# A change to a kernel

A Trainium2 kernel in raw Bass. Each change is traced through the code before it is run; then its result is given, and at the end why.

## The inputs

From the reference program:

~~~python
D_MODEL = 1024
BATCH = 1
SEQ = 256
DEPTH = 2
N_EVEN = (DEPTH + 1) // 2
N_ODD = DEPTH // 2
D_FF = 2816
RMS_EPS = 1e-6
ROPE_THETA = 10000.0
GLA_HEADS = 4
GLA_DK = 64
GLA_DV = 128
GLA_GATE_RANK = 16
GLA_GATE_TAU = 16.0
GLA_CHUNK = 64
POOL_WINDOWS = (2, 4, 8, 16)
POOL_GROUPS = 4
POOL_GROUP_DIM = 128
POOL_DIM = POOL_GROUPS * POOL_GROUP_DIM
ATT_HEADS = 8
ATT_KV_HEADS = 2
ATT_HEAD_DIM = 128
IDX_HEADS = 4
IDX_DIM = 64
TOPK_MAX = 256
Q_BLOCK = 128
EVEN_SIZES = (GLA_HEADS * GLA_DK, GLA_HEADS * GLA_DK, GLA_HEADS * GLA_DV, GLA_HEADS * GLA_DV, GLA_GATE_RANK, POOL_DIM)
EVEN_IN = sum(EVEN_SIZES)
EVEN_SPLITS = tuple(int(s) for s in np.cumsum(EVEN_SIZES)[:-1])
EVEN_MIX = GLA_HEADS * GLA_DV + POOL_DIM
ODD_SIZES = (ATT_HEADS * ATT_HEAD_DIM, ATT_KV_HEADS * ATT_HEAD_DIM, ATT_KV_HEADS * ATT_HEAD_DIM, IDX_HEADS * IDX_DIM, IDX_DIM, IDX_HEADS)
ODD_IN = sum(ODD_SIZES)
ODD_SPLITS = tuple(int(s) for s in np.cumsum(ODD_SIZES)[:-1])
DEPTH_2 = 1
def setup_inputs(seed=0):
    out = dict(first_inputs(seed))
    for name, value in second_inputs(seed + 1).items():
        if name != "x":
            out[name + "_2"] = value
    return out
def setup_inputs(seed=0):
    import zlib
    import numpy as np
    out = dict(_drawn_inputs(seed))
    spreads = {}
    factors = {'ffn2_norm': 3.265,
     'gla_out_norm': 3.535,
     'pool_scale': 2.679,
     'ffn1_norm_2': 6.562,
     'mix_norm_2': 8.0,
     'mla_q_lat_norm_2': 8.0,
     'mla_kv_lat_norm_2': 8.0,
     'mla_q_nope_gain_2': 8.0,
     'mla_q_rope_gain_2': 8.0,
     'mla_k_nope_gain_2': 8.0,
     'mla_k_rope_gain_2': 8.0,
     'fox_q_gain_2': 8.0,
     'fox_k_gain_2': 8.0,
     'b_gate_2': 37.188,
     'ffn2_norm_2': 7.416}
    for name, (base, spread) in spreads.items():
        noise = np.random.default_rng([zlib.crc32(name.encode()), seed]).standard_normal(out[name].shape)
        drawn = base * np.exp(spread * noise) if base else spread * noise
        out[name] = __import__('jax').numpy.asarray(drawn.astype(out[name].dtype))
    for name, factor in factors.items():
        out[name] = (out[name] * factor).astype(out[name].dtype)
    return out
~~~

## The kernel

This version passes the check below. Parts that the changes do not touch are left out, as marked.

~~~python
from contextlib import ExitStack
import numpy as np
import concourse.bass as bass
from concourse import mybir
ALU = mybir.AluOpType
ACT = mybir.ActivationFunctionType
AX = mybir.AxisListType.X
F32 = mybir.dt.float32
F32R = mybir.dt.float32r
I32 = mybir.dt.int32
D = 1024
FF = 2816
EPS = 1e-6
# ... lines 14 to 52 left out
class Signal:
    def __init__(self, sem, step=1):
        self.sem, self.step, self.count, self.at, self.known = sem, step, 0, {}, False
    def mark(self, *names):
        self.count += self.step
        for n in names:
            assert self.at.get(n) == (self.count if self.known else None), n
            self.at[n] = self.count
        return self.sem
    def __getitem__(self, name):
        return self.sem, (self.at[name] if self.known else 0)
    def now(self):
        return self.sem, self.count
# ... lines 66 to 70 left out
    def wait_ge(self, sem, value):
        if self.seen.get(sem.name, 0) < value:
            self.seen[sem.name] = value
            self.e.wait_ge(sem, value)
# ... lines 75 to 123 left out
def program(nc, T, out):
    with ExitStack() as ctx:
        def sb(name, shape, dt=F32, c=ctx):
            return c.enter_context(nc.sbuf_tensor(name, shape, dt))
        def signal(name, step=1):
            return Signal(ctx.enter_context(nc.semaphore(name)), step)
        ps = ctx.enter_context(nc.psum_tensor("ps", [128, 8, 512], F32))
        s_raw = [signal(f"s_raw{i}", 16) for i in range(RAW)]
        s_first = [signal(f"s_first{j}", 16) for j in range(4)]
        s_xp = [signal(f"s_x0{j}", 16) for j in range(4)]
        s_x1 = signal("s_x1", 16)
        s_const = signal("s_const", 16)
        s_rows = signal("s_rows", 16)
        s_mix = signal("s_mix", 16)
        s_gate = signal("s_gate", 16)
        s_pos = signal("s_pos", 16)
        s_out = signal("s_out", 16)
        s_hi = signal("s_hi")
        s_lo = signal("s_lo")
        s_mm = signal("s_mm")
        s_turn = signal("s_turn")
        s_act = signal("s_act")
        s_dve = signal("s_dve")
        s_pool = signal("s_pool")
        signals = s_raw + s_first + s_xp + [s_x1, s_const, s_rows, s_mix, s_gate, s_pos, s_out,
                                           s_hi, s_lo, s_mm, s_turn, s_act, s_dve, s_pool]
        raw = sb("raw", [128, RAW, 2048])
        whi = sb("whi", [128, SPLIT, 2048], F32R)
        wlo = sb("wlo", [128, SPLIT, 2048], F32R)
        X = sb("X", [128, 2, D])
        XT = Turned(sb("xt_hi", [128, 8, 256], F32R), sb("xt_lo", [128, 8, 256], F32R))
        YT = Turned(sb("yt_hi", [128, 8, 256], F32R), sb("yt_lo", [128, 8, 256], F32R))
        ident = sb("ident", [128, 128])
        early = ctx.enter_context(ExitStack())
        G = sb("G", [128, 128])
        junk = sb("junk", [128, 512])
        ssq = sb("ssq", [128, 2, 2])
# ... lines 161 to 166 stand in the diff
        ssum = sb("ssum", [128, 2])
        causal = sb("causal", [128, 2, 256])
        trig = sb("trig", [128, 2, 3, 80])
        def col_jobs(name, w, K, ranges, act, key):
            return [Job(f"{name}{i}", w, full_blocks(K), [r] if isinstance(r, tuple) else r, act, key)
                    for i, r in enumerate(ranges)]
        wi1, wo1, wi2, wo2 = (T[n] for n in ("ffn1_wi", "ffn1_wo", "ffn2_wi", "ffn2_wo"))
        a1 = Ffn("a1", "in", wi1[0], 0, wi1[0], FF, wo1[0], XT)
        a2 = Ffn("a2", "gla", wi2[0], 0, wi2[0], FF, wo2[0], XT)
        b1 = Ffn("b1", "a2", wi1[1], 0, wi1[1], FF, wo1[1], XT)
        b2 = Ffn("b2", "dsa", wi2[1], 0, wi2[1], FF, wo2[1], XT)
        c1 = Ffn("c1", "b2", T["ffn1_w_gate_2"][0], 0, T["ffn1_w_up_2"][0], 0, T["ffn1_w_down_2"][0], XT)
        c2 = Ffn("c2", "mla", T["ffn2_w_gate_2"][0], 0, T["ffn2_w_up_2"][0], 0, T["ffn2_w_down_2"][0], XT)
        ga, gqk, gu, gv, gg = col_jobs("gla", T["even_w_in"][0], D,
                                       [(1536, 16), (0, 512), (1552, 512), (512, 512), (1024, 512)], XT, ("xt", "a1"))
        g_out = col_jobs("gla_out", T["even_w_out"][0], D, [(0, 512), (512, 512)], YT, ("yt", "gla"))
        for j in g_out:
            j.blocks = [(512, 4, 128), (0, 4, 128)]
        di, dk, dq0, dq1, dv = col_jobs("dsa", T["odd_w_in"][0], D,
                                        [(1536, 324), (1024, 256), (0, 512), (512, 512), (1280, 256)], XT, ("xt", "b1"))
        d_out = col_jobs("dsa_out", T["odd_w_out"][0], D, [(0, 512), (512, 512)], YT, ("yt", "dsa"))
        lat, fq, fk, fv, *gate2 = col_jobs("mla", T["w_in_2"][0], D, [[(0, 352), (1888, 8)], (352, 512), (864, 512), (1376, 512)]
                                           + [(1896 + 512 * i, 512) for i in range(4)], XT, ("xt", "c1"))
        qb = [Job(f"qb{i}", T["mla_w_qb_2"][0], [(0, 2, (128, 64))], [c], YT, ("yt", "lat")) for i, c in enumerate([(0, 512), (512, 256)])]
        kvb = [Job(f"kvb{i}", T["mla_w_kvb_2"][0], [(0, 1, 128)], [(512 * i, 512)], YT, ("yt", "lat"), 2) for i in range(2)]
        bm = col_jobs("bm", T["w_branch_mla_2"][0], 512, [(0, 512), (512, 512)], YT, ("yt", "mla"))
        bf = col_jobs("bf", T["w_branch_fox_2"][0], 512, [(0, 512), (512, 512)], YT, ("yt", "fox"))
        for j in bf:
            j.k_off = 4
        c_out = col_jobs("c_out", T["w_o_2"][0], D, [(0, 512), (512, 512)], XT, ("xt", "mixed"))
        def together(a, b):
            return [(a, 0), (b, 0), (a, 1), (b, 1)]
        plan = (a1.order() + together(ga, gqk) + both(gu) + both(gv) + both(gg) + together(*g_out)
                + a2.order() + b1.order()
                + together(di, dk) + both(dq0) + both(dq1) + both(dv) + together(*d_out)
                + b2.order() + c1.order()
                + together(lat, fq) + both(fk) + [(fv, 0), (qb[0], 0), (fv, 1), (qb[1], 0)]
# ... lines 204 to 238 left out
        for name, src, n in gain_rows:
# ... lines 240 to 261 left out
        class Attention:
            def __init__(self, name, room, second=None):
# ... lines 264 to 271 left out
                self.P1 = room(name + "P1", [128, 4, 128])
# ... lines 273 to 319 left out
            room2 = [sb("d_tmp3", [128, 512], F32, sc), sb("d_tmp4", [128, 512], F32, sc)]
            wi = sb("d_wi", [128, 2, 4], F32, sc)
            QIT = sb("d_qit", [64, 4, 256], F32, sc)
            KIT = sb("d_kit", [64, 256], F32, sc)
            R1 = sb("d_r", [128, 4, 256], F32, sc)
            R0 = sb("d_r0", [128, 4, 128], F32, sc)
            I2 = sb("d_i2", [128, 2, 256], F32, sc)
            I3 = sb("d_i3", [128, 2, 256], F32, sc)
            m8 = sb("d_m8", [128, 2, 8], F32, sc)
            bias = sb("d_bias", [128, 2, 256], F32, sc)
            dQT = sb("d_qt", [128, 8, 256], F32, sc)
            dKT = sb("d_kt", [128, 2, 256], F32, sc)
            dat = Attention("d_", lambda n, s: sb(n, s, F32, sc))
        fin = ctx.enter_context(ExitStack())
        final_gain = sb("final_gain", [128, D], F32, fin)
        with ExitStack() as sc:
            b2.room(lambda *a: sb(*a, c=sc))
        with ExitStack() as sc:
            c1.room(lambda *a: sb(*a, c=sc))
        fin.close()
        with ExitStack() as sc:
            LAT = sb("m_lat", [128, 2, 360], F32, sc)
            SG = sb("m_sg", [128, 2, 2048], F32, sc)
            QF = sb("m_qf", [128, 2, 768], F32, sc)
            KVF = sb("m_kvf", [128, 2, 1024], F32, sc)
            FQ = sb("m_fq", [128, 2, 512], F32, sc)
            FK = sb("m_fk", [128, 2, 512], F32, sc)
            FV = sb("m_fv", [128, 2, 512], F32, sc)
            mQT = sb("m_qt", [96, 8, 256], F32, sc)
            mKT = sb("m_kt", [96, 8, 256], F32, sc)
            sq = sb("m_sq", [128, 512], F32, sc)
            KR = sb("m_kr", [128, 2, 96], F32, sc)
            FT = sb("m_ft", [128, 2, 80], F32, sc)
            C = sb("m_c", [80, 3, 256], F32, sc)
            fc = sb("m_fc", [80, 18], F32, sc)
            rope_gain = sb("m_rg", [128, 2, 32], F32, sc)
# ... lines 356 to 364 stand in the diff
            cos, sin, nsin = (bc(trig[:, tt, i, f0:f0 + step * (f - 1) + 1:step], 1, heads) for i in range(3))
            a, b = (s[:, 0:heads * 2 * f].rearrange("p (h b f) -> p h b f", h=heads, b=2) for s in spare)
            return a, b, [(b[:, :, 0, :], x[:, :, 1, :], nsin), (a[:, :, 0, :], x[:, :, 0, :], cos),
                          (b[:, :, 1, :], x[:, :, 0, :], sin), (a[:, :, 1, :], x[:, :, 1, :], cos)]
        def head_views(buf, w, lo, hi):
            return [buf[:, tt, 0:8 * w].rearrange("p (h n) -> p h n", h=8)[:, :, lo:hi] for tt in range(2)]
        norm_views = {"fq": head_views(FQ, 64, 0, 64), "fk": head_views(FK, 64, 0, 64),
                      "q": head_views(QF, 96, 0, 64) + head_views(QF, 96, 64, 96), "k": head_views(KVF, 128, 0, 64)}
        norm_room = [junk, sq]
        before_norm = {"fq": None, "fk": "fq", "q": "fk", "k": "q"}
        before_rs = {"in": None, "a1": "in", "gla": "a1", "a2": "gla", "b1": "a2", "dsa": "b1", "b2": "dsa",
                     "fin": "b2", "c1": "fin", "mla": "c1"}
        def sync(e):
            q = Waits(e)
            def load(v):
                job, i = plan[v]
                k0, nk, nr = job.blocks[i]
                s = s_raw[v % RAW]
                if v >= RAW:
                    q.wait_ge(*s_lo[v - RAW, "all"])
                if isinstance(nr, tuple):
                    (c0, wd), = job.cols
                    for j, n in enumerate(nr):
                        e.dma_start(raw[0:n, v % RAW, j * wd:(j + 1) * wd], job.w[k0 + 128 * j:k0 + 128 * j + n, c0:c0 + wd]).then_inc(
                            s.mark((v, j), *([v] if j == len(nr) - 1 else [])), 16)
                    return
                slot = raw[0:nr, v % RAW, 0:nk * job.width].rearrange("p (k n) -> p k n", k=nk)
                at = 0
                for c0, n, *own in job.cols:
                    src = (own or [job.w])[0][k0:k0 + nk * nr, c0:c0 + n].rearrange("(k p) n -> p k n", p=nr)
                    e.dma_start(slot[:, :, at:at + n], src).then_inc(s.mark((v, at), *([v] if at + n == job.width else [])), 16)
                    at += n
            x = T["x"][0].rearrange("(t p) d -> p t d", p=128)
            for j in range(4):
                e.dma_start(X[:, :, 128 * j:128 * j + 128], x[:, :, 128 * j:128 * j + 128]).then_inc(s_xp[j].mark("x"), 16)
            load(1)
# ... lines 401 to 405 left out
            for name, src, n in gain_rows:
                g = gcols[name]
                e.dma_start(rows[g:g + n, 0:src.shape[1]], src).then_inc(s_rows.mark(name), 16)
# ... lines 409 to 418 left out
        def tensor(e):
# ... lines 420 to 534 left out
            def probabilities(at, g, i):
# ... lines 536 to 547 left out
                give((name, "p", g, 1), s_dve[name, "P1", g])
            def values(at, g, v, width, key, kt0):
# ... lines 550 to 552 left out
                q.wait_ge(*s_dve[name, "P1", g])
                per = 128 // width
                for h in range(4):
# ... lines 556 to 558 left out
                    t = e.matmul(o[:, 128:256], v(h, 1), at.P1[:, h, :], start=False, stop=True)
                t.then_inc(s_turn.mark((name, "v", g)), 1)
                give((name, "v", g), s_dve[key, kt0 + 4 // per - 1])
            def gla():
# ... lines 563 to 597 left out
                def level(lv):
                    w = lv % 2
                    pair = take(("lv", lv))
                    q.wait_ge(*s_pool["qx", lv])
# ... lines 602 to 683 left out
            def dsa():
# ... lines 685 to 708 left out
                def key_turn():
                    pair = take("dkt")
                    q.wait_ge(*s_pool["dk", 1])
# ... lines 712 to 717 left out
                def query_turn(n):
                    pair = take(("dqt", n))
                    q.wait_ge(*s_pool["dq", n])
# ... lines 721 to 778 left out
            def mla():
# ... lines 780 to 795 left out
                def fox_turn(g):
                    q.wait_ge(*s_pool["hn", "fq"])
# ... lines 798 to 802 left out
                def fox_scores(g):
                    q.wait_ge(*s_act["fxk", g])
                    q.wait_ge(*s_pool["fox_rows"])
                    scores(mat, ("f", g), lambda h: mQT[:, 4 * g + h, :], lambda h: mKT[:, 4 * g + h, :], 80)
                    scored(mat, ("f", g))
                def fox_values(g):
                    q.wait_ge(*s_act["fv"])
                    values(mat, ("f", g), lambda h, st: FV[:, st, 64 * (4 * g + h):64 * (4 * g + h) + 64], 64, ("yt", "fox"), 4 + 2 * g)
# ... lines 811 to 817 left out
                def mla_turn(g):
                    q.wait_ge(*s_pool["qrope", 1])
                    head_turn(("mq", g), QF, lambda h: 96 * h, 96, g)
                    give(("mq", g), s_act["mq", g])
                    q.wait_ge(*s_pool["hn", "k"])
                    head_turn(("mk", g), KVF, lambda h: 128 * h, 64, g)
                    give(("mk", g), s_act["mk", g])
                def mla_scores(g):
                    q.wait_ge(*s_act["mk", g])
                    scores(mat, ("m", g), lambda h: mQT[:, 4 * g + h, :], lambda h: mKT[:, 4 * g + h, :], 96)
                    scored(mat, ("m", g))
                def mla_values(g):
                    q.wait_ge(*s_act["kv", 1])
                    values(mat, ("m", g), lambda h, st: KVF[:, st, 128 * (4 * g + h) + 64:128 * (4 * g + h) + 128], 64, ("yt", "mla"), 2 * g)
# ... lines 832 to 861 left out
                probabilities(mat, ("f", 0), 0)
# ... lines 863 to 868 left out
                probabilities(mat, ("f", 1), 1)
# ... lines 870 to 883 left out
                probabilities(mat, ("m", 0), 0)
# ... lines 885 to 887 left out
                probabilities(mat, ("m", 1), 1)
# ... lines 889 to 912 left out
            def mixed_turn(n):
                q.wait_ge(*s_dve["mixed", n])
                src = (FQ, FK)[n]
                turn(("mixt", n), [[src[:, tt, 128 * b:128 * b + 128] for tt in range(2)] for b in range(4)], ("xt", "mixed"), 4 * n)
            warm = take("warm")
            q.wait_ge(*s_dve["warm"])
            for i in range(WARM):
                t = e.matmul(warm.ap[:, i % 2, :], junk[:, 0:128], junk[:, :], start=True, stop=True)
# ... lines 921 to 943 left out
        def scalar(e):
# ... lines 945 to 968 left out
            def squares(x, n):
# ... lines 970 to 976 left out
                for tt in range(2):
                    q.wait_ge(*s_act.now())
                    e.activation(junk[:, :], X[:, tt, 512 * n:512 * n + 512], ACT.Square,
                                 accum_out=ssq[:, tt, n:n + 1]).then_inc(s_act.mark(("sq", x, n, tt)), 1)
            def scaled(name, dst, job, rs, lo=0, hi=None):
                q.wait_ge(*s_mm[job.name, 1])
                pair = Pair(job.name)
                for tt in range(2):
                    t = e.mul(dst(tt), pair.ap[:, tt, lo:hi or job.width], rs[:, tt:tt + 1])
                t.then_inc(s_act.mark(name), 1)
            def ffn(f):
                name, g, u = f.name, f.g, f.u
                def silus(c):
# ... lines 990 to 992 left out
                    q.wait_ge(*s_dve["rs", f.x])
# ... lines 994 to 1061 left out
            def gla():
                def level_weights(lv):
# ... lines 1064 to 1067 left out
                    if lv > 2:
                        q.wait_ge(*s_pool["qx", lv - 2])
# ... lines 1070 to 1076 left out
                q.wait_ge(*s_dve["rs", "a1"])
# ... lines 1078 to 1110 left out
                for i in range(8):
# ... lines 1112 to 1115 left out
                    e.activation(junk[:, c], pair.ap[:, tt, c], ACT.Square, accum_out=s8[:, i:i + 1]).then_inc(s_act.mark(("gsq", i)), 1)
# ... lines 1117 to 1124 left out
            def dsa():
# ... lines 1126 to 1132 left out
                q.wait_ge(*s_dve["rs", "b1"])
# ... lines 1134 to 1141 left out
                for tt, dst in ((1, R1), (0, R0)):
                    w = 128 * (tt + 1)
                    q.wait_ge(*s_turn["is", tt])
                    e.activation(dst[:, :, :], Pair(("is", tt)).flat[:, 0:4 * w].rearrange("p (h s) -> p h s", h=4),
# ... lines 1146 to 1171 left out
            def mla():
                def norm_squares(name):
                    for i, x in enumerate(norm_views[name]):
                        n = x.shape[2]
                        dst = norm_room[i % 2][:, 0:8 * n].rearrange("p (h n) -> p h n", h=8)
# ... lines 1177 to 1180 left out
                        q.wait_ge(*s_act.now())
                        e.activation(dst, x, ACT.Square).then_inc(s_act.mark(("hnsq", name, i)), 1)
                def fox_turn(g):
                    for name, dst, scale in (("fxq", mQT, 0.125), ("fxk", mKT, gain("fxg", 0, 64))):
                        q.wait_ge(*s_turn[name, g])
                        e.mul(dst[0:64, 4 * g:4 * g + 4, :], Pair((name, g)).flat[0:64, :].rearrange("p (h t) -> p h t", h=4),
# ... lines 1187 to 1199 left out
                q.wait_ge(*s_dve["rs", "c1"])
# ... lines 1201 to 1203 left out
                for tt in range(2):
                    for i, (c0, n) in enumerate(((0, 192), (192, 128), (320, 32))):
                        q.wait_ge(*s_act.now())
                        e.activation(junk[:, 0:n], LAT[:, tt, c0:c0 + n], ACT.Square,
# ... lines 1208 to 1220 left out
                q.wait_ge(*s_dve["rs", "lat"])
# ... lines 1222 to 1229 left out
                softmax(mat, ("f", 0), 0)
                softmax(mat, ("f", 1), 1)
# ... lines 1232 to 1234 left out
                probabilities(mat, ("f", 0))
# ... lines 1236 to 1240 left out
                probabilities(mat, ("f", 1), ("f", 0))
# ... lines 1242 to 1250 left out
                softmax(mat, ("m", 0), 0)
                softmax(mat, ("m", 1), 1)
                unit()
                unit()
                probabilities(mat, ("m", 0), ("f", 1))
                unit()
                turned(("m_", "v", ("m", 0)), YT, 0, None, (128,) * 2)
                probabilities(mat, ("m", 1), ("m", 0))
# ... lines 1259 to 1291 left out
            ffn(a1)
            gla()
            ffn(a2)
            ffn(b1)
            dsa()
            ffn(b2)
            ffn(c1)
            mla()
            ffn(c2)
        def vector(e):
            q = Waits(e)
            at_unit = [0]
            norm_done = [s_dve.now()]
            def after_mine():
                q.wait_ge(*s_dve.now())
            def unit():
                v = at_unit[0]
                at_unit[0] += 1
                if v < len(plan):
                    ps_ = pieces(v)
                    for p in ps_:
                        low(v, *p, done=p is ps_[-1])
            def low(v, js, n, c, done):
                q.wait_ge(*s_hi[v, js[0]])
                e.tensor_tensor(wlo[0:n, v % SPLIT, c], raw[0:n, v % RAW, c], whi[0:n, v % SPLIT, c].bitcast(F32),
                                ALU.subtract).then_inc(s_lo.mark(*[(v, j) for j in js], *([(v, "all")] if done else [])), 1)
            def turned(name, key, act, kt0, gains, rows=(128,) * 4):
                pair = Pair(name)
                for b in range(0, len(rows), 2):
                    q.wait_ge(*s_act[name, "hi", b])
                    for i in range(b, min(b + 2, len(rows))):
                        n = rows[i]
                        src, h, l = pair.flat[0:n, 256 * i:256 * i + 256], act.hi[0:n, kt0 + i, :], act.lo[0:n, kt0 + i, :]
                        if gains is None:
                            t = e.tensor_tensor(l, src, h.bitcast(F32), ALU.subtract)
                        else:
                            t = e.scalar_tensor_tensor(l, src, gains(i)[0:n, :], h.bitcast(F32), ALU.mult, ALU.subtract)
# ... lines 1329 to 1335 stand in the diff
                    e.tensor_scalar(nv[:, c:c + m], src[:, c:c + m], s, EPS, ALU.mult, ALU.add).then_inc(s_dve.mark(), 1)
                after_mine()
                e.tensor_scalar(a.bitcast(I32), v.bitcast(I32), 1, None, ALU.logical_shift_right).then_inc(s_dve.mark(), 1)
                after_mine()
                e.tensor_scalar(y.bitcast(I32), a.bitcast(I32), -1.0, 1597463007.0, ALU.mult, ALU.add).then_inc(s_dve.mark(), 1)
                for c in (1.0, 1.0 / 4, 1.0 / 16):
                    after_mine()
                    e.tensor_tensor(a, y, y, ALU.mult).then_inc(s_dve.mark(), 1)
                    after_mine()
                    e.scalar_tensor_tensor(b, a, c, v, ALU.mult, ALU.mult).then_inc(s_dve.mark(), 1)
                    after_mine()
# ... lines 1347 to 1352 stand in the diff
                q.wait_ge(*s_act["sq", x, 1, 1])
                q.wait_ge(*norm_done[0])
                e.tensor_tensor(ssum[:, :], ssq[:, :, 0], ssq[:, :, 1], ALU.add).then_inc(s_dve.mark(("ssum", x)), 1)
                after_mine()
                rsqrt(ssum[:, :], 2, [(0, 2, 1.0 / D)], dst[:, :], name)
            def add_to_x(version, n, job, scale, turned_x, squared):
                pair = Pair(job.name)
                q.wait_ge(*s_turn["xt", turned_x, n])
                q.wait_ge(*s_act["sq", squared, n, 1])
                for tt in range(2):
                    q.wait_ge(*s_mm[job.name, tt])
                    xs = X[:, tt, 512 * n:512 * n + 512]
                    e.scalar_tensor_tensor(xs, pair.ap[:, tt, :], scale, xs, ALU.mult, ALU.add).then_inc(s_dve.mark(("x", version, n, tt)), 1)
            def ffn(f, rs=None):
                name, g, u, d = f.name, f.g, f.u, f.d
                rs = rs or f.x
                def combine(c):
                    s, w, up0 = c % 2, f.widths[c], 0 if c < 5 else 256
                    pair = Pair(u[c].name)
                    q.wait_ge(*s_mm[u[c].name, 1])
                    if c >= 2:
                        q.wait_ge(*s_turn["h", name, c - 2, 1])
                    for tt in range(2):
                        q.wait_ge(*s_act["silu", name, c, tt])
                        e.scalar_tensor_tensor(f.H[:, s, tt, 0:w], pair.ap[:, tt, up0:up0 + w], RS[:, tt:tt + 1], f.SG[:, s, tt, 0:w],
                                               ALU.mult, ALU.mult).then_inc(s_dve.mark(("H", name, c, tt)), 1)
                def flip(c):
                    nq = f.widths[c] // 128
                    pair = Pair(("h", name, c))
                    for tt in range(2):
                        q.wait_ge(*s_act["hh", name, c, tt])
                        hh, ll = (a[:, 4 * c:4 * c + nq, 128 * tt:128 * tt + 128] for a in (f.hT.hi, f.hT.lo))
                        src = pair.ap[:, tt, 0:128 * nq].rearrange("p (q t) -> p q t", q=nq)
                        names = [((name, "ht"), 4 * c + i) for i in range(nq)] if tt == 1 else []
                        e.tensor_tensor(ll, src, hh.bitcast(F32), ALU.subtract).then_inc(s_dve.mark(*names), 1)
                unit()
                turn_x(f.x, 1)
                unit()
                if f is a1:
                    row_scale("in", RS, ("rs", "in"))
# ... lines 1393 to 1415 left out
                add_to_x(name, 0, d[0], 0.5, f.x, rs)
# ... lines 1417 to 1421 left out
                add_to_x(name, 1, d[1], 0.5, f.x, rs)
                if f is not c2 and f is not b2:
                    row_scale(name, RS, ("rs", name))
# ... lines 1425 to 1434 left out
            def third_scale():
                row_scale("fin", RS, "rs_fin")
                after_mine()
                e.tensor_tensor(RS[:, :], RS[:, :], RF[:, :], ALU.mult).then_inc(s_dve.mark(("rs", "b2")), 1)
            def all_gains():
# ... lines 1440 to 1442 left out
                for dst, a, b, n in (("mxk", "mqn", "mkn", 1), ("fxg", "fxq", "fxk", 1), ("fc", "fin", "f1c", 8)):
                    t = e.tensor_tensor(G[:, gcols[dst]:gcols[dst] + n], G[:, gcols[a]:gcols[a] + n], G[:, gcols[b]:gcols[b] + n], ALU.mult)
                    t.then_inc(s_dve.mark(*(["gains"] if dst == "fc" else [])), 1)
            def rotation_tables():
# ... lines 1447 to 1459 left out
                e.tensor_scalar(kk[:, :, :], ang[:, :, :], float(1 / (2 * np.pi)), MAGIC, ALU.mult, ALU.add).then_inc(s_dve.mark(), 1)
                after_mine()
                e.tensor_scalar(kk[:, :, :], kk[:, :, :], MAGIC, None, ALU.subtract).then_inc(s_dve.mark(), 1)
                for c, a, b in ((c1_, ang, r_), (c2_, r_, ang), (c3_, ang, r_)):
                    after_mine()
                    e.scalar_tensor_tensor(b[:, :, :], kk[:, :, :], -c, a[:, :, :], ALU.mult, ALU.add).then_inc(s_dve.mark(), 1)
# ... lines 1466 to 1470 left out
                e.tensor_scalar(ang[:, :, :], kk[:, :, :], -1.0, float(np.pi / 2), ALU.mult, ALU.add).then_inc(s_dve.mark("cos_in"), 1)
                q.wait_ge(*s_act["sin"])
                e.tensor_scalar(trig[:, :, 2, :], trig[:, :, 1, :], -1.0, None, ALU.mult).then_inc(s_dve.mark("trig"), 1)
            def log_sigmoid(z, e_, scale, name):
# ... lines 1475 to 1480 left out
                e.scalar_tensor_tensor(z, e_, -scale, z, ALU.mult, ALU.add).then_inc(s_dve.mark(), 1)
            def rotate(x, heads, f0, step, f, spare, tt, name):
# ... lines 1483 to 1485 left out
                for dst, src, table in parts:
                    e.tensor_tensor(dst, src, table, ALU.mult).then_inc(s_dve.mark(), 1)
                after_mine()
                e.tensor_tensor(x, a, b, ALU.add).then_inc(s_dve.mark(name), 1)
            def logits(at, g, i, scale, over, before=None):
                name = at.name
                for tt in (1, 0):
# ... lines 1493 to 1497 left out
                    src = Pair((name, "s", g, tt)).flat[:, 0:4 * w].rearrange("p (h s) -> p h s", h=4)
                    e.scalar_tensor_tensor(L, src, scale, bc(over[:, tt, 0:w], 1, 4), ALU.mult, ALU.add).then_inc(s_dve.mark((name, "L", g, tt)), 1)
# ... lines 1500 to 1512 left out
            def probabilities(at, g, before=None):
# ... lines 1514 to 1517 left out
                e.tensor_copy(at.P1[:, :, :], Pair((name, "p", g, 1)).flat[:, 0:512].rearrange("p (h t) -> p h t", h=4)).then_inc(s_dve.mark((name, "P1", g)), 1)
            def gla():
# ... lines 1520 to 1528 left out
                def place(lv):
                    src = Pair(("lv", lv)).flat.rearrange("p (h n) -> p h n", h=4)
                    q.wait_ge(*s_turn["lv", lv])
                    if lv == 8:
                        e.tensor_copy(STX[:, :, :], src[:, :, 0:128]).then_inc(s_dve.mark(("picked", 8)), 1)
                        return
                    m = bc(masks[:, 256 * lv if lv == 0 else 256 + 128 * (lv - 1):256 + 128 * lv], 1, 4)
                    if lv == 0:
                        q.wait_ge(*s_mix["gla"])
                        q.wait_ge(*s_pool["st"])
                        e.copy_predicated(ST[:, :, :, :].rearrange("p h a i -> p h (a i)"), m, src).then_inc(s_dve.mark(("picked", 0)), 1)
# ... lines 1540 to 1543 left out
                    sr = src[:, :, 0:128].rearrange("p h (n c) -> p h n c", c=s)
# ... lines 1545 to 1557 left out
                for hp in range(2):
                    e.tensor_scalar(Z[:, hp, :], Pair("z").ap[:, hp, 0:256], gain("gb", hp), None,
                                    ALU.add).then_inc(s_dve.mark(*(["z"] if hp else [])), 1)
                log_sigmoid(Z[:, :, :], E[:, :, :], 1.0 / 16.0, "z")
                q.wait_ge(*s_pool["ones"])
                after_mine()
                for hp in range(2):
                    e.tensor_tensor_scan(B[:, hp, :], ones[:, :], Z[:, hp, :], 0.0, ALU.mult, ALU.add).then_inc(s_dve.mark(*(["b"] if hp else [])), 1)
# ... lines 1566 to 1591 left out
                rsqrt(s8[:, :], 8, [(0, 8, 1.0 / 128)], r8[:, :], "r8")
# ... lines 1593 to 1606 left out
                row_scale("gla", RS, ("rs", "gla"))
            def dsa():
# ... lines 1609 to 1631 left out
                for h in range(4):
                    for tt in (1, 0):
# ... lines 1634 to 1637 left out
                        else:
                            e.scalar_tensor_tensor(acc, rel[tt][:, h, :], wi[:, tt, h:h + 1], acc, ALU.mult, ALU.add).then_inc(s_dve.mark(), 1)
                    after_mine()
                q.wait_ge(*s_rows["all"])
                for tt in (1, 0):
                    acc = held[tt][0]
                    e.scalar_tensor_tensor(acc, causal[:, tt, 0:128 * (tt + 1)], OUTSIDE / HIDE, acc, ALU.mult, ALU.add).then_inc(s_dve.mark(), 1)
# ... lines 1645 to 1650 left out
                for tt in (1, 0):
# ... lines 1652 to 1656 left out
                    e.scalar_tensor_tensor(bias[:, tt, 0:w], causal[:, tt, 0:w], 1.0, alt, ALU.mult, ALU.add).then_inc(s_dve.mark(), 1)
# ... lines 1658 to 1677 left out
                row_scale("dsa", RS, ("rs", "dsa"))
            def mla():
                def head_norm(name, on_pool):
                    views = norm_views[name]
                    for i, x in enumerate(views):
                        n = x.shape[2]
                        src = norm_room[i % 2][:, 0:8 * n].rearrange("p (h n) -> p h n", h=8)
                        q.wait_ge(*s_act["hnsq", name, i])
                        q.wait_ge(*norm_done[0])
                        e.tensor_reduce(s24[:, 8 * i:8 * i + 8], src, AX, ALU.add).then_inc(s_dve.mark(("hns", name, i)), 1)
                    after_mine()
                    if name in ("fk", "k"):
                        q.wait_ge(*s_pool["hn", before_norm[name]])
                    k = len(views)
                    rsqrt(s24, 8 * k, [(8 * i, 8, 1.0 / x.shape[2]) for i, x in enumerate(views)], r24[:, 0:8 * k], ("hnr", name))
# ... lines 1693 to 1697 left out
                def gate(i):
# ... lines 1699 to 1701 left out
                    for tt in range(2):
                        x = SG[:, tt, 512 * i:512 * i + 512]
                        e.scalar_tensor_tensor(x, pair.ap[:, tt, :], RS[:, tt:tt + 1], x, ALU.mult, ALU.add).then_inc(
# ... lines 1705 to 1712 left out
                q.wait_ge(*s_pool["ft"])
# ... lines 1714 to 1718 left out
                rsqrt(s24, 6, [(0, 2, 1.0 / 192), (2, 2, 1.0 / 128), (4, 2, 1.0 / 32)], r_lat[:, :], ("rs", "lat"))
                q.wait_ge(*s_pool["kr"])
                q.wait_ge(*s_gate["all"])
                for tt in range(2):
# ... lines 1723 to 1725 left out
                    rotate(kr.rearrange("p (h b f) -> p h b f", h=1, b=2), 1, 64, 1, 16, kr_room, tt, ("kr", tt))
# ... lines 1727 to 1729 left out
                e.tensor_scalar(C[64:80, 0, :], Pair("ft").ap[64:80, 1, 0:256], G[64:80, gcols["bff"]:gcols["bff"] + 1], None,
                                ALU.add).then_inc(s_dve.mark("fz"), 1)
# ... lines 1732 to 1735 left out
                q.wait_ge(*s_pool["c_ones"])
                after_mine()
                e.tensor_tensor_scan(C[64:80, 1, :], C[64:80, 2, :], C[64:80, 0, :], 0.0, ALU.mult, ALU.add).then_inc(s_dve.mark("c"), 1)
# ... lines 1739 to 1743 left out
                logits(mat, ("f", 0), 0, 1.0, causal)
                logits(mat, ("f", 1), 1, 1.0, causal, ("fxk", 1))
                normalise(mat, ("f", 0), 0)
                normalise(mat, ("f", 1), 1)
                unit()
                unit()
                probabilities(mat, ("f", 0))
# ... lines 1751 to 1755 left out
                probabilities(mat, ("f", 1), ("f", 0))
# ... lines 1757 to 1761 left out
                logits(mat, ("m", 0), 0, 96.0 ** -0.5, causal, ("m_", "p", ("f", 0), 1))
                logits(mat, ("m", 1), 1, 96.0 ** -0.5, causal, ("m_", "p", ("f", 1), 1))
                normalise(mat, ("m", 0), 0)
                normalise(mat, ("m", 1), 1)
# ... lines 1766 to 1768 left out
                probabilities(mat, ("m", 0), ("f", 1))
                unit()
                turned(("m_", "v", ("m", 0)), ("yt", "mla"), YT, 0, None, (128,) * 2)
                probabilities(mat, ("m", 1), ("m", 0))
# ... lines 1773 to 1784 left out
                for n in range(2):
# ... lines 1786 to 1790 left out
                    for tt in range(2):
# ... lines 1792 to 1794 left out
                        e.tensor_tensor(mixed[n][:, tt, :], mixed[n][:, tt, :], gs, ALU.add).then_inc(s_dve.mark(*([("mixed", n)] if tt else [])), 1)
# ... lines 1796 to 1798 left out
                unit()
                add_to_x("mla", 0, c_out[0], 1.0, "c1", "c1")
                turn_x("mla", 0)
                unit()
                add_to_x("mla", 1, c_out[1], 1.0, "c1", "c1")
                row_scale("mla", RS, ("rs", "mla"))
            e.memset(junk[:, :], 0.0).then_inc(s_dve.mark("warm"), 1)
            e.memset(rows[:, :], 0.0).then_inc(s_dve.mark("rows"), 1)
            q.wait_ge(*s_turn["g0"])
            e.tensor_copy(G0[:, :], Pair("g0").ap[:, 0, 0:8]).then_inc(s_dve.mark("g0"), 1)
            after_mine()
            for j, p in enumerate(pieces(0)):
                q.wait_ge(*s_act["x0", j])
                e.scalar_tensor_tensor(XT.lo[:, j, :], Pair(("x0", j // 2)).ap[:, j % 2, 0:256], G0[:, j:j + 1], XT.hi[:, j, :].bitcast(F32),
                                       ALU.mult, ALU.subtract).then_inc(s_dve.mark((("xt", "in"), j)), 1)
                low(0, *p, done=j == 3)
            at_unit[0] = 1
            unit()
            ffn(a1)
            gla()
            ffn(a2)
            ffn(b1)
            dsa()
            ffn(b2)
            ffn(c1, "fin")
            mla()
            ffn(c2)
        def gpsimd(e):
            q = Waits(e)
            def after_mine():
                q.wait_ge(*s_pool.now())
            def rotate(x, heads, f0, step, f, spare, tt, name):
                a, b, parts = rope_parts(x, heads, f0, step, f, spare, tt)
                q.wait_ge(*s_act["cos"])
                q.wait_ge(*s_dve["trig"])
                after_mine()
                for dst, src, table in parts:
# ... lines 1836 to 1846 stand in the diff
                e.dma_start(win1[:, :, :], T["c_win1"].rearrange("p (g t) -> p g t", g=4)).then_inc(s_mix.mark(), 16)
                e.dma_start(pw[:, :, :], T["pool_w"][0].rearrange("g c d -> c g d")).then_inc(s_mix.mark(), 16)
                e.dma_start(gw[:, :], T["gla_gate_w"][0]).then_inc(s_mix.mark("gla"), 16)
                e.memset(ST[:, :, :, :], 0.0).then_inc(s_pool.mark("st"), 1)
                e.memset(Kx[:, :, :, :], 0.0).then_inc(s_pool.mark("kx0"), 1)
                e.memset(ones[:, :], 1.0).then_inc(s_pool.mark("ones"), 1)
                for lv in range(1, 9):
                    s, w = (LEVELS + [128])[lv - 1], lv % 2
                    ev = Ex[:, w, :, :].rearrange("p h (n w) -> p (h n) w", w=2 * s)
                    kv = Kx[:, w, :, :].rearrange("p h (n w) -> p (h n) w", w=2 * s)
                    kt = gKT[:, :, :].rearrange("p h (n w) -> p (h n) w", w=2 * s)
                    qt = gQT[:, :, :].rearrange("p h (n w) -> p (h n) w", w=2 * s)
                    qx = Qx[:, w, :, :].rearrange("p h (n w) -> p (h n) w", w=s)
                    q.wait_ge(*s_act["ex", lv, 0])
                    q.wait_ge(*s_dve["gkt"])
                    if lv > 2:
                        q.wait_ge(*s_turn["lv", lv - 2])
                    else:
                        q.wait_ge(*s_pool["kx0"])
                    e.tensor_tensor(kv[:, :, 0:s], kt[:, :, 0:s], ev[:, :, 0:s], ALU.mult).then_inc(s_pool.mark(("kx", lv)), 1)
                    q.wait_ge(*s_act["ex", lv, 1])
                    e.tensor_tensor(qx, qt[:, :, s:2 * s], ev[:, :, s:2 * s], ALU.mult).then_inc(s_pool.mark(("qx", lv)), 1)
            def dsa():
                q.wait_ge(*s_act["dk"])
                for tt in range(2):
                    rotate(dK[:, tt, :].rearrange("p (h b f) -> p h b f", h=2, b=2), 2, 0, 1, 64, room2, tt, ("dk", tt))
                q.wait_ge(*s_act["dq", 0])
                for tt in range(2):
                    rotate(dQ[:, tt, 0:512].rearrange("p (h b f) -> p h b f", h=4, b=2), 4, 0, 1, 64, room2, tt, ("dq", 0) if tt else ("dq", 0, 0))
                q.wait_ge(*s_act["dq", 1])
                rotate(dQ[:, 1, 512:1024].rearrange("p (h b f) -> p h b f", h=4, b=2), 4, 0, 1, 64, room2, 1, ("dq", 1))
            def mla():
                phase_done(c1)
                e.dma_start(fc[:, :], T["c_forget"]).then_inc(s_gate.mark(), 16)
                e.dma_start(rope_gain[:, 0, :], T["mla_q_rope_gain_2"][0].partition_broadcast(128)).then_inc(s_gate.mark(), 16)
                e.dma_start(rope_gain[:, 1, :], T["mla_k_rope_gain_2"][0].partition_broadcast(128)).then_inc(s_gate.mark(), 16)
                for tt in range(2):
                    e.dma_start(SG[:, tt, :], T["b_gate_2"][0].rearrange("a b -> (a b)").partition_broadcast(128)).then_inc(
                        s_gate.mark(*(["all"] if tt else [])), 16)
                after_mine()
                e.memset(KR[:, :, :], 0.0).then_inc(s_pool.mark("kr"), 1)
                after_mine()
                e.memset(FT[:, :, :], 0.0).then_inc(s_pool.mark("ft"), 1)
                after_mine()
                e.memset(C[64:80, 2, :], 1.0).then_inc(s_pool.mark("c_ones"), 1)
                def head_norm(name):
                    views = norm_views[name]
                    q.wait_ge(*s_dve["hnr", name])
                    for i, x in enumerate(views):
                        after_mine()
                        t = e.tensor_tensor(x, x, r24[:, 8 * i:8 * i + 8].unsqueeze(2).broadcast_to([128, 8, x.shape[2]]), ALU.mult)
                        t.then_inc(s_pool.mark(*([("hn", name)] if i == len(views) - 1 else [])), 1)
                head_norm("fq")
                q.wait_ge(*s_dve["c"])
                q.wait_ge(*s_gate["all"])
                c = C[64:80, 1, :]
                for h in range(8):
                    after_mine()
                    e.tensor_scalar(mQT[64:80, h, :], c, fc[64:80, 0:1], fc[64:80, 2 + h:3 + h], ALU.mult, ALU.add).then_inc(s_pool.mark(), 1)
                    after_mine()
                    e.tensor_scalar(mKT[64:80, h, :], c, fc[64:80, 1:2], fc[64:80, 10 + h:11 + h], ALU.mult, ALU.add).then_inc(
                        s_pool.mark(*(["fox_rows"] if h == 7 else [])), 1)
                head_norm("q")
                for tt, x in enumerate(head_views(QF, 96, 64, 96)):
                    after_mine()
                    e.tensor_tensor(x, x, bc(rope_gain[:, 0, :], 1, 8), ALU.mult).then_inc(s_pool.mark(), 1)
                    q.wait_ge(*s_turn["latt"])
# ... lines 1914 to 1919 stand in the diff
            gla()
            dsa()
            q.wait_ge(*s_mm[d_out[1].at[1], 1])
            q.wait_ge(*s_act["sq", "dsa", 1, 1])
            q.wait_ge(*s_dve["rs", "dsa"])
            e.dma_start(final_gain[:, :], T["final_norm"].partition_broadcast(128)).then_inc(s_mix.mark("fin"), 16)
            mla()
        for build in (tensor, sync, scalar, vector, gpsimd):
            build(Counting())
        for s in signals:
            s.restart()
        block = ctx.enter_context(nc.Block())
        @block.sync
        def _(e):
            sync(e)
        @block.tensor
        def _(e):
            tensor(e)
        @block.vector
        def _(e):
            vector(e)
        @block.scalar
        def _(e):
            scalar(e)
        @block.gpsimd
        def _(e):
            gpsimd(e)
_INS = ["x", "positions", "ffn1_norm", "ffn1_wi", "ffn1_wo", "mix_norm", "ffn2_norm", "ffn2_wi", "ffn2_wo", "even_w_in",
        "gla_gate_w", "gla_gate_b", "gla_out_norm", "pool_w", "pool_scale", "even_w_out", "odd_w_in", "odd_w_out",
        "final_norm", "positions_2", "ffn1_norm_2", "ffn1_w_gate_2", "ffn1_w_up_2", "ffn1_w_down_2", "mix_norm_2",
        "w_in_2", "mla_q_lat_norm_2", "mla_w_qb_2", "mla_kv_lat_norm_2", "mla_w_kvb_2", "mla_q_nope_gain_2",
        "mla_q_rope_gain_2", "mla_k_nope_gain_2", "mla_k_rope_gain_2", "fox_q_gain_2", "fox_k_gain_2",
        "fox_b_f_2", "w_branch_mla_2", "w_branch_fox_2", "b_gate_2", "w_o_2", "ffn2_norm_2", "ffn2_w_gate_2",
        "ffn2_w_up_2", "ffn2_w_down_2"]
def kernel(**inputs):
    import concourse.bacc as bacc
# ... lines 1956 to 1968 left out
~~~

## The check

Each version is built for the chip and then run in the instruction-level simulator with its race detector on. The run must end, and the outputs must be finite and agree with the reference within bounds. A version can fail by a data race, a semaphore race, a deadlock, NaN or inf, wrong values, a read of memory that it has not written, or a refusal by the build. The simulator fills memory that was never written with NaN and refuses most reads of bytes that still belong to an earlier tile.

## Change 1, to the kernel above

~~~diff
--- before.py
+++ after.py
@@ -161,6 +161,7 @@
         nv = sb("nv", [128, 32])
         na = sb("na", [128, 32])
         nb = sb("nb", [128, 32])
+        half = sb("half", [128, 32])
         ny = sb("ny", [128, 32])
         RS = sb("RS", [128, 2])
         RF = sb("RF", [128, 2])
@@ -356,9 +357,9 @@
             s24 = sb("m_s", [128, 32], F32, sc)
             r24 = sb("m_r", [128, 32], F32, sc)
             r_lat = sb("m_rl", [128, 6], F32, sc)
-            kr_room = [sb("m_kr1", [128, 32], F32, sc), sb("m_kr2", [128, 32], F32, sc)]
             q_room = [LAT[:, 0, 0:256], LAT[:, 1, 0:256]]
             mat = Attention("m_", lambda n, s: sb(n, s, F32, sc), (FQ[:, :, :].rearrange("p b n -> p (b n)"), FK[:, 0, :]))
+            kr_room = [mat.P1[:, 0, 0:32], mat.P1[:, 0, 32:64]]
         with ExitStack() as sc:
             c2.room(lambda *a: sb(*a, c=sc))
         def rope_parts(x, heads, f0, step, f, spare, tt):
@@ -1329,7 +1330,7 @@
                         t.then_inc(s_dve.mark((key, kt0 + i)), 1)
             def turn_x(x, n):
                 turned(("xt", x, n), ("xt", x), XT, 4 * n, lambda i: gains_of[x](4 * n + i))
-            def rsqrt(src, n, scales, dst, name):
+            def rsqrt_old(src, n, scales, dst, name):
                 v, a, b, y = nv[:, 0:n], na[:, 0:n], nb[:, 0:n], ny[:, 0:n]
                 q.wait_ge(*norm_done[0])
                 for c, m, s in scales:
@@ -1347,6 +1348,21 @@
                     e.scalar_tensor_tensor(y, b, 3.0, y, ALU.subtract, ALU.mult).then_inc(s_dve.mark(), 1)
                 after_mine()
                 e.tensor_scalar(dst, y, -1.0 / 8, None, ALU.mult).then_inc(s_dve.mark(name), 1)
+                norm_done[0] = s_dve.now()
+            def rsqrt(src, n, scales, dst, name):
+                if name != ("rs", "in"):
+                    return rsqrt_old(src, n, scales, dst, name)
+                v, a, b, y = nv[:, 0:n], na[:, 0:n], nb[:, 0:n], ny[:, 0:n]
+                q.wait_ge(*norm_done[0])
+                for c, m, s in scales:
+                    e.tensor_scalar(nv[:, c:c + m], src[:, c:c + m], s, EPS, ALU.mult, ALU.add).then_inc(
+                        s_dve.mark(*([("mean", name)] if c + m == n else [])), 1)
+                q.wait_ge(*s_pool["root", name])
+                e.tensor_tensor(a, y, y, ALU.mult).then_inc(s_dve.mark(), 1)
+                after_mine()
+                e.scalar_tensor_tensor(b, a, -0.5, v, ALU.mult, ALU.mult).then_inc(s_dve.mark(), 1)
+                after_mine()
+                e.scalar_tensor_tensor(dst, b, 1.5, y, ALU.add, ALU.mult).then_inc(s_dve.mark(name), 1)
                 norm_done[0] = s_dve.now()
             def row_scale(x, dst, name):
                 q.wait_ge(*s_act["sq", x, 0, 1])
@@ -1836,11 +1852,16 @@
                     e.tensor_tensor(dst, src, table, ALU.mult).then_inc(s_pool.mark(), 1)
                 after_mine()
                 e.tensor_tensor(x, a, b, ALU.add).then_inc(s_pool.mark(name), 1)
+            def root(name, n):
+                q.wait_ge(*s_dve["mean", name])
+                after_mine()
+                e.tensor_tensor(ny[:, 0:n], nv[:, 0:n], half[:, 0:n], ALU.pow).then_inc(s_pool.mark(("root", name)), 1)
             def phase_done(f):
                 q.wait_ge(*s_mm[f.d[1].at[5], 1])
                 q.wait_ge(*s_act["sq", f.name, 1, 1])
                 q.wait_ge(*s_dve["rs", f.name])
             def gla():
+                root(("rs", "in"), 2)
                 phase_done(a1)
                 e.dma_start(masks[:, :], T["c_masks"]).then_inc(s_mix.mark(), 16)
                 e.dma_start(win0[:, :, :], T["c_win0"].rearrange("p (g t) -> p g t", g=4)).then_inc(s_mix.mark(), 16)
@@ -1914,6 +1935,7 @@
                     q.wait_ge(*s_dve["kr", 1])
                     rotate(x.rearrange("p h (b f) -> p h b f", b=2), 8, 64, 1, 16, q_room, tt, ("qrope", tt))
                 head_norm("k")
+            e.memset(half[:, :], -0.5).then_inc(s_pool.mark("half"), 1)
             e.dma_start(pos_i[0:2, :], T["positions"].rearrange("a (t p) -> (a t) p", p=128)).then_inc(s_pos.mark(), 16)
             e.dma_start(pos_i[2:4, :], T["positions_2"].rearrange("a (t p) -> (a t) p", p=128)).then_inc(s_pos.mark(), 16)
             e.dma_start(inv[:, :], T["c_inv"]).then_inc(s_pos.mark("all"), 16)
~~~

### Trace

1. Hunks in order.
 - Persistent SBUF gains `half`, `[128, 32]` F32, 128 bytes per partition.
 - In the mla scope the two `[128, 32]` tensors of `kr_room` go. The name now means `mat.P1[:, 0, 0:32]` and `mat.P1[:, 0, 32:64]`, bound after `mat`.
 - `rsqrt` becomes `rsqrt_old`.
 - A new `rsqrt` branches on `name != ("rs", "in")`. For that one name it uses `nv`, `na`, `nb`, `ny`, the `s_dve` name `("mean", name)` and the `s_pool` name `("root", name)`.
 - GpSimd gains `root`, which writes `ny[:, 0:n]` from `nv` and `half`.
 - `gla()` on GpSimd calls `root(("rs", "in"), 2)` ahead of `phase_done(a1)`.
 - The GpSimd stream now begins with a memset of `half` that marks `"half"`.

2. Space. 128 bytes are added for the whole kernel and 256 are removed in the mla scope, so that scope ends 128 bytes lower. The other scopes grow by 128 bytes. Their totals cannot be formed from the printed lines, and the growth is small.

3. Are the names consistent? `row_scale("in", RS, ("rs", "in"))` reaches `rsqrt(ssum[:, :], 2, [(0, 2, 1.0 / D)], dst[:, :], name)`. There is one scale triple with c=0, m=2, n=2, so `c + m == n` holds and the mark is `("mean", ("rs", "in"))`. GpSimd waits for `s_dve["mean", name]`, which is the same tuple. It marks `("root", name)` and Vector waits for `s_pool["root", name]`. In the counting pass `__getitem__` returns 0, so building Vector before GpSimd raises no lookup error. In the second pass `mark` asserts the recorded counts, which hold when both passes walk the same code. Other callers pass `"r8"`, `"rs_fin"`, `("hnr", name)`, `("rs", "lat")` and the like; all of these take the old branch.

4. Who writes `half` and `nv` before the first GpSimd read? The memset of `half` is the first GpSimd instruction and takes `s_pool` to 1. Three DMA issues follow, which increment `s_pos` and not `s_pool`. Then `root` waits for the mean, and `after_mine()` waits for `s_pool` ≥ 1. The page on the GPSIMD engine in the Trainium skill warns that consecutive Pool instructions are no barrier between Q7 cores; here the wait on the memset's own increment stands between them. `nv[:, 0:2]` is written by the Vector `tensor_scalar` whose increment is the awaited one. Columns 0:2 of `half` lie inside the memset's 32. Nothing read is unwritten.

5. The Vector side of the same exchange.
 - After the mean, `q.wait_ge(*s_pool["root", name])` waits for `s_pool` = 2, the increment carried by the power instruction. `e.tensor_tensor(a, y, y, ALU.mult)` then reads `ny` after the write has landed.
 - Next, `after_mine()` covers the write of `na` and also every earlier `s_dve` count, `nv` among them, before `b = a * -0.5 * v`.
 - A second `after_mine()` stands before `dst = (b + 1.5) * y`.
 - Does `b` read `v` too early? That wait answers it, and the path Vector mean → GpSimd root → Vector orders it as well.
 - `ssum` itself is covered by the `after_mine()` in `row_scale`.

6. Can GpSimd overwrite `ny` while an older Vector read is open? In the printed Vector order the only `row_scale` before this is none: `row_scale("in", ...)` stands in `ffn(a1)`, the first phase. Later, `rsqrt_old` for `("rs", "a1")` starts with a wait on `norm_done[0]`, set after the final multiplication of the new branch. Since Vector had already waited for the root, GpSimd's reads of `nv` had finished too. No write-after-read is left open.

7. Deadlock? The GpSimd stream before the mean wait is one memset and three DMA issues, none of them behind a wait. Vector reaches the mean after `unit()`, `turn_x("in", 1)` and `unit()`, plus the waits on the squares. Does one of those depend on GpSimd work behind the root? Before the change GpSimd sat in `phase_done(a1)` at that point, which itself waits for `s_dve["rs", "a1"]`, a later value than the mean. Hence nothing up to the mean could have depended on work past that place. The cycle is absent.

8. Semaphore race? Only GpSimd instructions increment `s_pool`, by one each, and `after_mine()` separates memset 1 from power 2. The next marks are the memsets in `gla()` after `phase_done(a1)`, far behind the root. Value 2 can be met only by the intended increment. `s_dve` keeps its single incrementing engine.

9. Arithmetic. y = v^-0.5, a = y², b = -0.5·a·v ≈ -0.5, dst = (b + 1.5)·y ≈ y. The sign and factor are those of one Newton step on the reciprocal square root. Any small error in the power is squared away. v is a mean of squares plus 1e-6, so it is positive and yields no NaN. Values stay right.

10. Is the power legal? All three operands are SBUF F32 `[128, 2]`, at partition 0 and with equal shapes, so the Pool engine's ban on PSUM is respected. The Trainium skill does not say whether GpSimd's `tensor_tensor` takes `ALU.pow`. This remains the open risk of the change.

11. `kr_room` over `P1`. In `rope_parts`, heads=1 and f=16 give `s[:, 0:32]`; both new views are 32 wide and two-dimensional, so the rearrange gives `[128, 1, 2, 16]`. The views occupy columns 0–31 and 32–63 of head 0 and do not overlap each other. All four products write the full 32 columns of each before `e.tensor_tensor(x, a, b, ALU.add)`, after `after_mine()`.

12. Who else touches those bytes?
 - `P1` is written by `e.tensor_copy(at.P1[:, :, :], ...)` in `probabilities`, on Vector, first for `("f", 0)`, and read by TensorE in `values` after `s_dve[name, "P1", g]`.
 - In Vector's `mla` both `rotate(kr..., kr_room, tt, ("kr", tt))` calls come before `logits(mat, ("f", 0), ...)` and the first `probabilities`.
 - Between them stands `q.wait_ge(*s_pool["c_ones"])` with an `after_mine()` before the scan, which waits for the adds of both rotations. The copy is therefore ordered behind the last scratch read.
 - No later `rotate` on Vector uses the scratch, so no live `P1` is spoiled.

13. Could bytes of the c1 room lie under the new place of `P1`? Vector's first scratch write follows `q.wait_ge(*s_pool["kr"])`, a mark that GpSimd sets after `phase_done(c1)`. That waits for c1's last matmul, its squares and its `rs`. Any earlier owner in the c1 room would be finished when the scratch is first written.

14. Weighing. No fault was found. The riskiest new access is the GpSimd write of `ny` in the middle of a Vector sequence, closed by `q.wait_ge(*s_pool["root", name])`; the scratch shared with `P1` is closed by the `after_mine()` before the scan. What remains is acceptance of the power op and the space in scopes whose totals are unseen. The forecast is that the version will pass.

Verdict before the run: it passes the check (chance of passing: 86 in 100).

### Result

The version passed the check.

## Why change 1 passed

A near version failed with a data race:

~~~text
RaceCondition: Single-core race (core 0)
WRITE(junk) without proper synchronization with prior op READ(junk) which is DVE instruction #739, but this WRITE is only synchronized with DVE instructions through #713.
Prior Instruction I-9559 : DVE TensorTensor wait:S[s_dve]>=528 out=[dt.float32@m_kr_set+64:[[192, 128], [1, 32]]] in=[dt.float32@junk_set:[[512, 128], [1, 32]], dt.float32@junk_set+32:[[512, 128], [1, 32]]] op=AluOpType.add  update:S[s_dve]++1
Current Instruction I-11271 : ACT Activation wait:S[s_act]>=262 out=[dt.float32@junk_set:[[512, 128], [1, 512]]] in=[dt.float32@m_fq_set:[[1024, 128], [1, 512]], 0, 1, 0] func=ActivationFunctionType.Square  update:S[s_act]++1
~~~

From that version to this one:

~~~diff
--- before.py
+++ after.py
@@ -358,7 +358,7 @@
             r24 = sb("m_r", [128, 32], F32, sc)
             r_lat = sb("m_rl", [128, 6], F32, sc)
-            kr_room = [junk[:, 0:32], junk[:, 32:64]]
             q_room = [LAT[:, 0, 0:256], LAT[:, 1, 0:256]]
             mat = Attention("m_", lambda n, s: sb(n, s, F32, sc), (FQ[:, :, :].rearrange("p b n -> p (b n)"), FK[:, 0, :]))
+            kr_room = [mat.P1[:, 0, 0:32], mat.P1[:, 0, 32:64]]
         with ExitStack() as sc:
             c2.room(lambda *a: sb(*a, c=sc))
~~~

The place most easily broken is the scratch of the Vector `rotate(kr...)`. In this version `kr_room` is `mat.P1[:, 0, 0:32]` and `mat.P1[:, 0, 32:64]`. The only other printed writer of `P1` is the Vector copy `e.tensor_copy(at.P1[:, :, :], ...)` in `probabilities`. Both `rotate` calls precede it on the same engine, and `q.wait_ge(*s_pool["c_ones"])` followed by `after_mine()` before the scan waits for their adds. TensorE reads `P1` only behind `s_dve[name, "P1", g]`.

The near version differs only in the scratch: `junk[:, 0:32]` and `junk[:, 32:64]`. Its message names the pair. DVE instruction #739, I-9559, the add that reads `junk[:, 0:32]` and `junk[:, 32:64]`, and ACT I-11271, a Square that writes all 512 columns of `junk` from `m_fq`. The write was ordered only after DVE instructions through #713. That Square comes from `norm_squares`, since `norm_room = [junk, sq]`: ScalarE's waits did not cover the rotation's reads. The deciding rule, from the message and the code, is that a scratch buffer another engine rewrites needs a wait covering its last reader. With `P1`, ScalarE's `junk` writes no longer meet the rotation.

For the root, `q.wait_ge(*s_pool["root", name])` orders the `ny` write before Vector's read.

The trace in hindsight. The forecast was right. Steps 11 and 12 decided it: the scratch columns are disjoint, and the `after_mine()` before the scan separates them from the copy into `P1`. Step 6 holds, though "the only `row_scale` before this is none" is awkwardly put: no earlier call is printed, `row_scale("in", ...)` stands in the first phase, and the later `rsqrt_old` waits on `norm_done[0]`. No step of the trace was found false. The pass settles the doubt in step 10 only for the build and simulator: `ALU.pow` on GpSimd was accepted there; the chip was not run. It also settles the unseen space totals of step 2. Step 12 rests partly on left-out lines around `probabilities` and the rotations.

To carry over. When a scratch buffer moves to storage another phase uses, list every engine that reads or writes those bytes and find the wait that covers the last scratch read before the next write.
